# A change to a kernel

A Trainium2 kernel in raw Bass. Each change is traced through the code before it is run; then its result is given, and at the end why.

## The inputs

From the reference program:

~~~python
D_MODEL = 1024
BATCH = 1
SEQ = 1024
DEPTH = 2
GRID_W = 64
CTX_LEN = 256
HEAD_DIM = 64
HG_HEADS = 4
HG_DK = 64
HG_DV = 64
HG_CHUNK = 64
GQA_HEADS = 6
GQA_KV_HEADS = 2
NA_HEADS = 6
NA_KH_MAX = 8
NA_KW = 16
ATTN_BLOCK = 128
ROPE_THETA = 10000.0
NORM_EPS = 1e-6
N_MOD = 6
HG_W = HG_HEADS * HG_DV
GQA_W = GQA_HEADS * HEAD_DIM
GQA_KV_W = GQA_KV_HEADS * HEAD_DIM
NA_W = NA_HEADS * HEAD_DIM
MIX_W = HG_W + GQA_W + NA_W
IN_SIZES = (HG_W, HG_W, HG_W, HG_W, HG_W, GQA_W, GQA_KV_W, GQA_KV_W, NA_W, NA_W, NA_W)
IN_W = sum(IN_SIZES)
FFN_HIDDEN = ((8 * D_MODEL + 3 * 256 - 1) // (3 * 256)) * 256
DN_ALPHA = (2 * DEPTH) ** 0.25
DN_BETA = (8 * DEPTH) ** -0.25
kernel_name = 'hybrid_hgrn2_gqa_natten_deepnorm_dit'
_drawn_inputs = setup_inputs
def setup_inputs(seed: int = 0) -> dict:
    key = jax.random.key(seed)
    ks = jax.random.split(key, 17)
    f32 = jnp.float32
    def nrm(k, shape, s):
        return jax.random.normal(k, shape, f32) * s
    return {
        'x': nrm(ks[0], (BATCH, SEQ, D_MODEL), 1.0),
        'c': nrm(ks[1], (BATCH, D_MODEL), 1.0),
        'ctx': nrm(ks[2], (BATCH, CTX_LEN, D_MODEL), 1.0),
        'c_ctx': nrm(ks[3], (D_MODEL,), 1.0),
        'w_ada': nrm(ks[4], (DEPTH, D_MODEL, N_MOD * D_MODEL), 0.5 * D_MODEL ** -0.5),
        'b_ada': nrm(ks[5], (DEPTH, N_MOD * D_MODEL), 0.02),
        'w_in': nrm(ks[6], (DEPTH, D_MODEL, IN_W), D_MODEL ** -0.5),
        'hgrn_lb_logits': nrm(ks[7], (DEPTH, 2, HG_W), 1.0),
        'hgrn_norm': 1.0 + nrm(ks[8], (DEPTH, HG_DV), 0.02),
        'gqa_q_norm': 1.0 + nrm(ks[9], (DEPTH, HEAD_DIM), 0.02),
        'gqa_k_norm': 1.0 + nrm(ks[10], (DEPTH, HEAD_DIM), 0.02),
        'na_rpb': nrm(ks[11], (DEPTH, NA_HEADS, 2 * NA_KH_MAX - 1, 2 * NA_KW - 1), 0.1),
        'w_out': nrm(ks[12], (DEPTH, MIX_W, D_MODEL), DN_BETA * MIX_W ** -0.5),
        'w_ffn_in': nrm(ks[13], (DEPTH, D_MODEL, 2 * FFN_HIDDEN), D_MODEL ** -0.5),
        'w_ffn_out': nrm(ks[14], (DEPTH, FFN_HIDDEN, D_MODEL), DN_BETA * FFN_HIDDEN ** -0.5),
        'ln_g': 1.0 + nrm(ks[15], (DEPTH, 2, D_MODEL), 0.02),
        'ln_b': nrm(ks[16], (DEPTH, 2, D_MODEL), 0.02),
    }
def setup_inputs(seed=0):
    import zlib
    import numpy as np
    out = dict(_drawn_inputs(seed))
    spreads = {}
    factors = {'ctx': 6.798,
     'c_ctx': 3.203,
     'b_ada': 5.751,
     'hgrn_lb_logits': 8.0,
     'hgrn_norm': 43.927,
     'gqa_q_norm': 8.0,
     'gqa_k_norm': 8.0,
     'na_rpb': 64.0}
    for name, (base, spread) in spreads.items():
        noise = np.random.default_rng([zlib.crc32(name.encode()), seed]).standard_normal(out[name].shape)
        drawn = base * np.exp(spread * noise) if base else spread * noise
        out[name] = __import__('jax').numpy.asarray(drawn.astype(out[name].dtype))
    for name, factor in factors.items():
        out[name] = (out[name] * factor).astype(out[name].dtype)
    return out
~~~

## The kernel

This version passes the check below. Parts that the changes do not touch are left out, as marked.

~~~python
from contextlib import ExitStack
import concourse.bass as bass
from concourse import mybir
import numpy as np
F32 = mybir.dt.float32
F32R = mybir.dt.float32r
ALU = mybir.AluOpType
ACT = mybir.ActivationFunctionType
AX = mybir.AxisListType
P = 128
D = 1024
KB = D // P
SEQ, CTX = 1024, 256
NT = SEQ + CTX
TT = NT // P
DEPTH = 2
HD = 64
GRID_W = 64
# ... lines 19 to 30 left out
NEG = -1e30
HG_COL, GQ_COL, NA_COL = 0, 1280, 1920
CTX_QUERY_UNITS = (0, 1, 8, 9, 10, 11, 12, 15, 16, 17)
NA_KH, NA_KW = 8, 16
SLOTS = 14
MID = 9
# ... lines 37 to 41 left out
    def at(self, n):
        return n + self.base
    def done(self, n):
        self.base += n
# ... lines 46 to 57 left out
class Kernel:
    def __init__(self, nc, stack, a, out):
# ... lines 60 to 65 left out
        sb, dram = self.sb, self.dram
# ... lines 67 to 72 left out
        self.ident = sb(stack, "ident", [P, P])
# ... lines 74 to 87 left out
        self.psum = stack.enter_context(nc.psum_tensor("psum", [P, 8, 512], F32))
        self.set_a = self.psum[:, 0:3].rearrange("p a b -> p (a b)")
        self.set_b = self.psum[:, 3:6].rearrange("p a b -> p (a b)")
    def sb(self, stack, name, shape, dt=F32):
        self.tensors += 1
        return stack.enter_context(self.nc.sbuf_tensor(f"{name}_{self.tensors}", shape, dt))
    def dram(self, name, shape):
        return self.nc.dram_tensor(name, shape, F32, kind="Internal").ap()
    def sem(self, name):
        if name not in self.sems:
            self.sems[name] = Sem(self.nc, self.stack, name)
        return self.sems[name]
# ... lines 100 to 104 left out
        def sem(name):
            if name not in taken:
                taken[name] = self.spare.pop() if self.spare else Sem(self.nc, self.stack, f"stage_{name}_{self.stage_count()}")
                stack.callback(self.spare.append, taken[name])
            return taken[name]
        return sem
V_C, V_LNG, V_LNB, V_LBL, V_QN, V_KN, V_HN = 0, 16, 48, 80, 88, 90, 92
V_ROWS = 94
def setup(k):
    nc, a = k.nc, k.a
    with ExitStack() as st:
# ... lines 116 to 118 left out
        s_in, s_t, s_v, s_e, s_hm, s_hw = k.sem("rows_loaded"), k.sem("rows_turned"), k.sem("vec_step"), k.sem("lb_exp"), k.sem("head_mean"), k.sem("head_wide")
# ... lines 120 to 196 left out
        self.s_mm, self.s_v = k.sem("ada_mm"), k.sem("ada_out")
# ... lines 198 to 242 left out
    def done(self):
        for s, s_w in enumerate(self.s_w):
            s_w.done(16 * len(self.pieces[s::self.RING]))
        self.s_mm.done(len(self.pieces))
        self.s_v.done(self.steps)
class ModulationTiled(Modulation):
# ... lines 249 to 264 left out
    def copy(self, act, u):
        act.wait_ge(self.s_mm.h, self.s_mm.at(u + 1))
        if u >= 2:
            act.wait_ge(self.s_turned.h, self.s_turned.at(u - 1))
        self.k.nc.scalar.copy(self.rows[:, u % 2], self.k.psum[:, self.rows_bank, 0:self.W]).then_inc(self.s_copied.h, 1)
# ... lines 270 to 279 left out
    def done(self):
        super().done()
        self.s_copied.done(len(self.pieces))
        self.s_turned.done(len(self.pieces))
class ModulationRows(Modulation):
# ... lines 285 to 299 left out
    def copy(self, act, u):
        act.wait_ge(self.s_mm.h, self.s_mm.at(u + 1))
        self.k.nc.scalar.copy(self.rows[:, u], self.k.psum[:, self.bank, 0:self.W]).then_inc(self.s_copied.h, 1)
# ... lines 303 to 313 left out
    def done(self):
        super().done()
        self.s_copied.done(len(self.pieces))
        self.s_turned.done(1 if self.pieces else 0)
def turn_in(k, h_hi, h_lo, mod_ranges):
    nc = k.nc
    ROWS_IN = 4
    with ExitStack() as st:
# ... lines 322 to 328 left out
        s_t, s_x, s_m, s_hi, s_lo = (k.sem(x) for x in ("ln_turned", "ln_new_x", "ln_modulated", "ln_hi", "ln_lo"))
# ... lines 330 to 412 left out
        sem = k.stage_sems(stack)
# ... lines 414 to 417 left out
        self.s_z, self.s_r, self.s_pad, self.s_sk, self.s_b, self.s_m, self.s_cm, self.s_mid, self.s_st = (sem(x) for x in (
            "rpb_zero", "rpb_loaded", "rpb_padded", "rpb_skewed", "bias_loaded", "masks_loaded", "bias_masked", "bias_middle", "bias_stored"))
# ... lines 420 to 455 left out
    def done(self):
        self.s_z.done(1)
        for x in (self.s_r, self.s_pad, self.s_sk):
            x.done(16)
        self.s_m.done(32)
        self.s_b.done(12 * 16)
        self.s_cm.done(6)
        self.s_mid.done(6)
        self.s_st.done(6 * 16)
def linear(k, l, src, units, tokens, h_hi, h_lo, widths=None):
# ... lines 466 to 469 left out
    with ExitStack() as st:
# ... lines 471 to 474 left out
        s_hi, s_lo, s_mm, s_ev = (k.sem(x) for x in ("w_hi", "w_lo", "lin_products", "lin_out"))
        sets = (k.set_a, k.set_b)
        bias = BiasTables(k, l, st)
        stage = k.sb(st, "lin_stage", [P, 2, NT])
        s_st = [k.sem(f"lin_stored{s}") for s in range(2)]
        with nc.Block() as block:
# ... lines 481 to 547 left out
            def _(pe):
                pe.sem_inc(s_mm.h, 2)
                def unit(u, s, turn):
# ... lines 551 to 567 left out
def mix_out(k, l, tokens, h_hi, h_lo, y):
# ... lines 569 to 573 left out
    with ExitStack() as st:
        sem = k.stage_sems(st)
# ... lines 576 to 581 left out
        s_x, s_yhi, s_ylo, s_hi, s_lo, s_mm, s_ev = (sem(x) for x in (
            "residual_loaded", "mixed_hi", "mixed_lo", "out_w_hi", "out_w_lo", "out_products", "out_added"))
        sets = (k.set_a, k.set_b)
        with nc.Block() as block:
# ... lines 586 to 627 left out
            def _(dve):
# ... lines 629 to 631 left out
                def mixed(j):
                    dve.wait_ge(s_yhi.h, s_yhi.at(j + 1))
                    nc.vector.tensor_tensor(h_lo[:, j, 0:tokens], yin[:, j % RING, 0:tokens], h_hi[:, j, 0:tokens].bitcast(F32),
                                            ALU.subtract).then_inc(s_ylo.h, 1)
                def add(u):
# ... lines 637 to 654 left out
            def _(pe):
                for u in range(KB):
                    pe.wait_ge(s_lo.h, s_lo.at(u + 1))
# ... lines 658 to 673 left out
def residual_norm(k, l, sub, tokens, y, h_hi, h_lo, last, mod_ranges):
# ... lines 675 to 684 left out
    with ExitStack() as st:
        sem = k.stage_sems(st)
# ... lines 687 to 696 left out
        if last:
            s_x, s_t = sem("ln_new_x"), sem("ln_turned")
            s_row = [sem(f"rows_copied{t}") for t in range(TILES)]
            s_st = [sem(f"out_stored{s}") for s in range(2)]
        else:
            s_h, s_hi, s_lo, s_xa, s_xd = (sem(x) for x in ("ln_modulated", "ln_hi", "ln_lo", "ln_new_x_act", "ln_new_x_dve"))
# ... lines 703 to 709 left out
        def rows_copy(e, op, c, t):
            g = c * TILES + t
            e.wait_ge(s_t.h, s_t.at(g + 1))
            if g >= 2:
                e.wait_ge(s_st[g % 2].h, s_st[g % 2].at(16 * (g // 2)))
            op(rows_out[:, g % 2], k.psum[:, 4 + 2 * (g % 2):6 + 2 * (g % 2)].rearrange("p a b -> p (a b)")).then_inc(s_row[t].h, 1)
        with nc.Block() as block:
            @block.sync
            def _(sp):
                for u in range(min(mod.RING, n_m)):
                    mod.load(sp, u)
                for c in range(n_c):
# ... lines 722 to 725 left out
                    for t in range(TILES if last else 0):
                        g = c * TILES + t
                        sp.wait_ge(s_row[t].h, s_row[t].at(c + 1))
                        sp.dma_start(k.out[0, g * P:(g + 1) * P], rows_out[:, g % 2]).then_inc(s_st[g % 2].h, 16)
                if store:
                    sp.wait_ge(s_out.h, s_out.at(16 * n_c))
                if last:
                    for s in range(2):
                        sp.wait_ge(s_st[s].h, s_st[s].at(16 * n_c * TILES // 2))
            @block.scalar
            def _(act):
# ... lines 737 to 741 left out
                def root(c):
# ... lines 743 to 745 left out
                    nc.scalar.activation(rs[:, c % 2], k.psum[:, 2 + c % 2, 0:T], ACT.Sqrt, bias=k.eps_dn[:]).then_inc(s_root.h, 1)
                def modulated(c):
# ... lines 748 to 751 left out
                    if c >= 2:
                        act.wait_ge(s_lo.h, s_lo.at(c - 1))
                    for j in range(KB):
                        ins = nc.scalar.activation(hm[:, c % 2, j], y[:, j, c * T:(c + 1) * T], ACT.Identity,
                                                   bias=co[:, 1, j, m:m + 1], scale=co[:, 0, j, m:m + 1])
                    ins.then_inc(s_h.h, 1)
                def upper(c):
                    act.wait_ge(s_h.h, s_h.at(c + 1))
                    nc.scalar.copy(chunk(h_hi, c), hm[:, c % 2]).then_inc(s_hi.h, 1)
# ... lines 761 to 792 left out
            def _(pe):
# ... lines 794 to 806 left out
                def turn(c):
                    pe.wait_ge(s_x.h, s_x.at(c + 1))
                    for t in range(TILES):
# ... lines 810 to 815 left out
                        ins.then_inc(s_t.h, 1)
# ... lines 817 to 832 left out
            def _(dve):
                def centre(c):
                    dve.wait_ge(s_mu.h, s_mu.at(c + 1))
                    nc.vector.tensor_tensor(chunk(y, c), chunk(y, c), every_block(k.psum[:, c % 2, 0:T]), ALU.subtract).then_inc(s_zc.h, 1)
                def unit(c):
# ... lines 838 to 849 left out
                def lower(c):
                    dve.wait_ge(s_hi.h, s_hi.at(c + 1))
                    nc.vector.tensor_tensor(chunk(h_lo, c), hm[:, c % 2], chunk(h_hi, c).bitcast(F32), ALU.subtract).then_inc(s_lo.h, 1)
                if not last:
# ... lines 854 to 857 left out
                    nc.vector.tensor_tensor(co[:, 1], co[:, 1], shift, ALU.add).then_inc(s_co.h, 1)
# ... lines 859 to 881 left out
    else:
        for x in (s_h, s_hi, s_lo, s_xa, s_xd):
# ... lines 884 to 886 left out
def swiglu(k, l, tokens, h_hi, h_lo, y):
# ... lines 888 to 893 left out
    with ExitStack() as st:
# ... lines 895 to 905 left out
        s_hi = [k.sem(f"{x}_hi") for x in kinds]
        s_lo = [k.sem(f"{x}_lo") for x in kinds]
# ... lines 908 to 911 left out
        with nc.Block() as block:
            @block.sync
            def _(sp):
                def loads(j, first=False):
                    for n in range(3):
                        if not first:
                            sp.wait_ge(s_lo[n].h, s_lo[n].at(0) + j)
# ... lines 919 to 927 left out
            def _(act):
                def hi(n, j, first=False):
# ... lines 930 to 932 left out
                    nc.scalar.copy(w_hi[:, n], raw[:, n]).then_inc(s_hi[n].h, 1)
                def block_j(j, p, q, first=False, more=True):
# ... lines 935 to 944 left out
                    nc.scalar.copy(u_hi[:, q, 0:tokens], hid[:, 0:tokens]).then_inc(s_uhi.h, 1)
                    act.wait_ge(s_w[2].h, s_w[2].at(16) + j * 16)
                    nc.scalar.copy(d_hi[:, q], raw[:, 2]).then_inc(s_hi[2].h, 1)
# ... lines 948 to 957 left out
            def _(dve):
                def lo(n, j):
                    dve.wait_ge(s_hi[n].h, s_hi[n].at(1) + j)
                    nc.vector.tensor_tensor(w_lo[:, n], raw[:, n], w_hi[:, n].bitcast(F32), ALU.subtract).then_inc(s_lo[n].h, 1)
                def gather(p):
                    for o in range(KB):
                        dve.wait_ge(s_out.h, s_out.at(1 + o) + p * KB)
                        for m, t0, t1 in streams(tokens):
                            ins = nc.vector.scalar_tensor_tensor(out=y[:, o, t0:t1], in0=sets(o + 1)[:, t0:t1], scalar=gate[:, o, m:m + 1],
                                                                 in1=y[:, o, t0:t1], op0=ALU.mult, op1=ALU.add)
                        ins.then_inc(s_acc.h, 1)
                def block_j(j, q, before=None, first=False, more=True):
# ... lines 970 to 981 left out
                    nc.vector.tensor_tensor(u_lo[:, q, 0:tokens], hid[:, 0:tokens], u_hi[:, q, 0:tokens].bitcast(F32), ALU.subtract).then_inc(s_ulo.h, 1)
                    dve.wait_ge(s_hi[2].h, s_hi[2].at(1) + j)
                    nc.vector.tensor_tensor(d_lo[:, q], raw[:, 2], d_hi[:, q].bitcast(F32), ALU.subtract).then_inc(s_lo[2].h, 1)
# ... lines 985 to 997 left out
            def _(pe):
                def up(n, j):
                    pe.wait_ge(s_lo[n].h, s_lo[n].at(1) + j)
# ... lines 1001 to 1004 left out
                def down(p, last=False):
                    pe.wait_ge(s_lo[2].h, s_lo[2].at(2) + p * 2)
# ... lines 1007 to 1038 left out
    for n in range(3):
        for x in (s_hi, s_lo):
# ... lines 1041 to 1050 left out
def gqa_tiles(ctx):
    tiles = [(q, [(0, 0, 512), (512, 512, 512), (1024, 1024, 256)], [(t * P, P, t) for t in range(TT)], None)
             for q in range(SEQ // P)]
    return tiles + (ctx_tiles() if ctx else [])
def ctx_tiles():
    return [(q, [(0, SEQ, CTX)], [(i * P, P, SEQ // P + i) for i in range(CTX // P)], None)
            for q in range(SEQ // P, TT)]
def na_tiles(ctx):
    tiles = []
    for pair in range(ROWS // 2):
        k0, differ = window_start(pair)
        local = (NA_KH + differ) * GRID_W
        pieces = [(0, k0 * GRID_W, 512)] + [(512, (k0 + NA_KH) * GRID_W, GRID_W)] * differ + [(local, SEQ, CTX)]
        keys = [(i * P, P, k0 // 2 + i) for i in range(4)]
        keys += [(local + i * P, P, SEQ // P + i) for i in range(CTX // P)] + [(512, GRID_W, k0 // 2 + 4)] * differ
        slot = SLOTS if differ else k0 - 2 * pair + NA_KH - 2
        tiles.append((pair, pieces, keys, (local, slot)))
    return tiles + (ctx_tiles() if ctx else [])
def na_attention(k, l, ctx):
    nc = k.nc
    HEADS = 6
    tiles = na_tiles(ctx)
    n_t = len(tiles)
    N = HEADS * n_t
    n_q = max(t[0] for t in tiles) + 1
    tokens = n_q * P
    Q_BLOCK, K_BLOCK, V_BLOCK, Y_BLOCK = NA_COL // P, NA_COL // P + 3, NA_COL // P + 6, 5
    groups = []
    for n in range(N):
        keys = tiles[n % n_t][2]
# ... lines 1081 to 1087 stand in the diff
    n_s = (SLOTS + MID) * GRID_W
    with ExitStack() as st:
        sem = k.stage_sems(st)
        vraw = k.sb(st, "na_v_raw", [P, 3, NT])
        v6 = k.sb(st, "na_v", [P, TT, 3 * P])
        raw = k.sb(st, "na_qk", [P, 2, 2, NT])
        qst = k.sb(st, "na_q", [P, 2, NT], F32R)
# ... lines 1095 to 1100 stand in the diff
        nb = k.sb(st, "na_negmax", [P, 2])
        rsum = k.sb(st, "na_sum", [P, 2])
        rinv = k.sb(st, "na_inv", [P, 2])
# ... lines 1104 to 1111 stand in the diff
        def turned(x):
            return k.psum[:, 4 + x % 2]
        def out(n):
            return k.psum[:, 6 + n % 2, 0:HD]
        def y_banks(b):
            return (k.set_a, k.set_b)[b % 2][:, 0:tokens]
        low = slice(HD, P)
        with nc.Block() as block:
            @block.sync
            def _(sp):
                def head(h):
                    b, half = divmod(h, 2)
                    if h >= 2:
                        sp.wait_ge(s_lo.h, s_lo.at(h - 1))
                    for part in range(2):
                        rows = slice(part * HD, (part + 1) * HD)
                        mine = slice(half * HD, (half + 1) * HD)
                        sp.dma_start(raw[rows, half, 0], k.pj_dram[mine, Q_BLOCK + b]).then_inc(s_raw[half].h, 16)
# ... lines 1130 to 1141 stand in the diff
                for b in range(3):
                    if b % 2 == 0:
                        sp.wait_ge(s_yd.h, s_yd.at(b // 2 + 1))
                    else:
                        sp.wait_ge(s_ya.h, s_ya.at(1))
                    sp.dma_start(k.y_dram[:, Y_BLOCK + b, 0:tokens], yb[:, b]).then_inc(s_st.h, 16)
# ... lines 1148 to 1153 stand in the diff
                    nc.gpsimd.tensor_tensor(klo[:, half], raw[:, half, 1], khi[:, half].bitcast(F32), ALU.subtract)
                    nc.gpsimd.tensor_scalar(raw[:, half, 0], raw[:, half, 0], SCALE, None, ALU.mult).then_inc(s_qs.h, 1)
                    pool.wait_ge(s_qs.h, s_qs.at(h))
# ... lines 1157 to 1162 stand in the diff
                    if t >= 2:
                        pe.wait_ge(s_v.h, s_v.at(t - 1))
                    for b in range(3):
                        ins = nc.tensor.transpose(turned(t)[:, b * P:(b + 1) * P], vraw[:, b, t * P:(t + 1) * P], k.ident[:])
                    ins.then_inc(s_vt.h, 1)
                def scores(n):
                    h, t = n // n_t, tiles[n % n_t]
                    if n % n_t == 0:
                        pe.wait_ge(s_lo.h, s_lo.at(h + 1))
# ... lines 1172 to 1180 stand in the diff
                    if x == of_tile[n][0]:
                        pe.wait_ge(s_p.h, s_p.at(n + 1))
                    if x >= 2:
                        pe.wait_ge(s_pt.h, s_pt.at(x - 1))
                    for i, (col, rows, _) in enumerate(keys):
                        ins = nc.tensor.transpose(turned(x)[0:rows, i * P:(i + 1) * P], pr[:, n % 2, col:col + rows], k.ident[:])
                    ins.then_inc(s_t.h, 1)
                def product(x):
                    n, keys = groups[x]
                    h = n // n_t
                    if x == of_tile[n][0] and n >= 2:
                        pe.wait_ge(s_o.h, s_o.at(n - 1))
                    pe.wait_ge(s_pt.h, s_pt.at(x + 1))
                    for i, (_, rows, tile) in enumerate(keys):
                        ins = nc.tensor.matmul(out(n), pt[0:rows, x % 2, i * P:(i + 1) * P], v6[0:rows, tile, h * HD:(h + 1) * HD],
                                               start=x == of_tile[n][0] and i == 0, stop=x == of_tile[n][-1] and i == len(keys) - 1)
                    ins.then_inc(s_pv.h, 1)
                pe.wait_ge(s_vl.h, s_vl.at(48))
                for t in range(4):
                    values(t)
                scores(0)
                for t in range(4, TT):
                    values(t)
                scores(1)
                pe.wait_ge(s_v.h, s_v.at(TT))
                for x in range(n_g):
                    n = groups[x][0]
                    turn(x)
                    if x == of_tile[n][0] and n + 2 < N:
                        scores(n + 2)
                    if x:
                        product(x - 1)
                product(n_g - 1)
                for b in range(3):
                    if b == 2:
                        pe.wait_ge(s_yd.h, s_yd.at(1))
                    pe.wait_ge(s_o.h, s_o.at(N))
                    for q in range(n_q):
                        ins = nc.tensor.transpose(y_banks(b)[:, q * P:(q + 1) * P], o_n[:, b, q], k.ident[:])
                    ins.then_inc(s_yt.h, 1)
            @block.scalar
            def _(act):
                def stage(h):
                    half = h % 2
                    act.wait_ge(s_raw[half].h, s_raw[half].at(64 * (h // 2 + 1)))
                    if h >= 2:
# ... lines 1227 to 1232 stand in the diff
                    if n >= 2:
                        act.wait_ge(s_t.h, s_t.at(of_tile[n - 2][-1] + 1))
                    nc.scalar.activation(pr[:, n % 2, 0:width(t)], score(n)[:, 0:width(t)], ACT.Exp, bias=nb[:, n % 2:n % 2 + 1],
                                         accum_out=rsum[:, n % 2:n % 2 + 1]).then_inc(s_p.h, 1)
                def copy(x):
                    act.wait_ge(s_t.h, s_t.at(x + 1))
                    if x >= 2:
                        act.wait_ge(s_pv.h, s_pv.at(x - 1))
# ... lines 1241 to 1246 stand in the diff
                    nc.scalar.copy(v6[:, t], turned(t)[:, 0:3 * P]).then_inc(s_v.h, 1)
                probs(0)
                for n in range(N):
                    xs = of_tile[n]
                    copy(xs[0])
                    if n + 1 < N:
                        probs(n + 1)
                    for x in xs[1:]:
                        copy(x)
                    if n % n_t == 1 and n // n_t + 1 < HEADS:
                        stage(n // n_t + 1)
                act.wait_ge(s_yt.h, s_yt.at(2))
                nc.scalar.copy(yb[:, 1], y_banks(1)).then_inc(s_ya.h, 1)
# ... lines 1260 to 1274 stand in the diff
                def inverse(n):
                    dve.wait_ge(s_p.h, s_p.at(n + 1))
                    if n >= 2:
                        dve.wait_ge(s_o.h, s_o.at(n - 1))
                    nc.vector.reciprocal(rinv[:, n % 2:n % 2 + 1], rsum[:, n % 2:n % 2 + 1]).then_inc(s_ri.h, 1)
                def result(n):
                    b, half = divmod(n // n_t, 2)
                    dve.wait_ge(s_ri.h, s_ri.at(n + 1))
                    dve.wait_ge(s_pv.h, s_pv.at(of_tile[n][-1] + 1))
                    nc.vector.tensor_scalar(o_n[:, b, tiles[n % n_t][0], half * HD:(half + 1) * HD], out(n), rinv[:, n % 2:n % 2 + 1], None,
                                            ALU.mult).then_inc(s_o.h, 1)
                dve.wait_ge(s_hi.h, s_hi.at(1))
                nc.vector.scalar_tensor_tensor(out=qst[low, 0], in0=raw[low, 0, 0], scalar=SCALE, in1=qst[low, 0].bitcast(F32),
                                               op0=ALU.mult, op1=ALU.subtract)
                nc.vector.tensor_tensor(klo[:, 0], raw[:, 0, 1], khi[:, 0].bitcast(F32), ALU.subtract).then_inc(s_lo.h, 1)
                negmax(0)
                negmax(1)
                for n in range(N):
                    inverse(n)
                    if n + 2 < N:
                        negmax(n + 2)
                    result(n)
                for b in (0, 2):
                    dve.wait_ge(s_yt.h, s_yt.at(b + 1))
                    nc.vector.tensor_copy(yb[:, b], y_banks(b)).then_inc(s_yd.h, 1)
    for s in range(2):
        s_raw[s].done(3 * 64)
        s_bl[s].done(3 * 16)
# ... lines 1303 to 1314 stand in the diff
    s_yd.done(2)
    s_ya.done(1)
    s_st.done(48)
def gqa_attention(k, ctx, v2):
    nc = k.nc
    HEADS, PAIRS = 6, 3
    n_t = TT if ctx else SEQ // P
    tokens = n_t * P
    lat_chunks = [(0, 512), (512, 512)]
    key_chunks = [(0, 512), (512, 512), (1024, 256)]
    batches = [(0, 4), (4, 8)] + ([(8, 10)] if ctx else [])
    n_b = len(batches)
    def kv(h):
        return h // 3
    slot_of = {}
    for b in range(PAIRS):
        for kt in range(TT):
            for half in range(2):
                slot_of[("score", b, kt, half)] = len(slot_of)
            if kt == 0 and b:
                slot_of[("total", b - 1)] = len(slot_of)
        if ctx:
            slot_of[("ctx_score", b)] = len(slot_of)
            slot_of[("ctx_out", b)] = len(slot_of)
    slot_of[("total", PAIRS - 1)] = len(slot_of)
    n_slots = len(slot_of)
    with ExitStack() as st:
        sem = k.stage_sems(st)
# ... lines 1343 to 1350 left out
        pt = k.sb(st, "probs", [P, 3, 2, SEQ])
# ... lines 1352 to 1362 left out
        s_s, s_nb, s_hi2, s_lo2, s_mr, s_row = (sem(x) for x in (
            "scores", "score_negmax", "max_hi", "max_lo", "max_turned", "max_row"))
        s_u, s_p, s_pv, s_add, s_inv, s_o, s_cinv, s_co = (sem(x) for x in (
            "slot_written", "slot_read", "pv", "probs_added", "totals_inv", "out_done", "ctx_inv", "ctx_done"))
        s_st = [sem(f"stored{s}") for s in range(2)]
        def score_set(w):
            return (k.set_a, k.set_b)[w % 2]
        def slot(u):
# ... lines 1371 to 1379 left out
        with nc.Block() as block:
            @block.sync
            def _(sp):
# ... lines 1383 to 1396 left out
                for b in range(PAIRS):
                    sp.wait_ge(s_o.h, s_o.at(b + 1))
                    if ctx:
                        sp.wait_ge(s_co.h, s_co.at(b + 1))
                    sp.dma_start(k.y_dram[:, 2 + b, 0:tokens], yb[:, b % 2]).then_inc(s_st[b % 2].h, 16)
                sp.wait_ge(s_st[0].h, s_st[0].at(32))
                sp.wait_ge(s_st[1].h, s_st[1].at(16))
            @block.gpsimd
            def _(pool):
                pool.wait_ge(s_khi.h, s_khi.at(2))
                pool.wait_ge(s_klo.h, s_klo.at(1))
                nc.gpsimd.tensor_tensor(kx[0:HD, 1], kraw[0:HD, 1], khi[0:HD, 1].bitcast(F32), ALU.subtract).then_inc(s_klo.h, 1)
                low = slice(HD, P)
                for h in range(1, HEADS):
# ... lines 1411 to 1417 left out
                    nc.gpsimd.tensor_tensor(qs[low, h], qraw[low, h % 3, 0:tokens], qs[low, h].bitcast(F32), ALU.subtract).then_inc(s_qlo.h, 1)
            @block.scalar
            def _(act):
                def keys(v):
                    act.wait_ge(s_k[v].h, s_k[v].at(32))
                    nc.scalar.copy(khi[:, v], kraw[:, v]).then_inc(s_khi.h, 1)
                def queries(h):
# ... lines 1425 to 1427 left out
                    nc.scalar.copy(qm[0:HD, h], qs[0:HD, h].bitcast(F32)).then_inc(s_qm.h, 1)
                def rows(h):
                    for i, (t0, t1) in enumerate(batches):
                        n = h * n_b + i
                        act.wait_ge(s_mr.h, s_mr.at(n + 1))
                        nc.scalar.copy(qm[HD:HD + 2, h, t0 * P:t1 * P], k.psum[HD:HD + 2, 6 + n % 2, 0:(t1 - t0) * P]).then_inc(s_row.h, 1)
# ... lines 1434 to 1442 left out
                def take(u, dst, src, func=ACT.Exp):
                    act.wait_ge(s_u.h, s_u.at(u + 1))
                    nc.scalar.activation(dst, src, func).then_inc(s_p.h, 1)
                def total(b):
# ... lines 1447 to 1449 left out
                    take(u, tot[:], slot(u).rearrange("p a t -> p (a t)"), ACT.Copy)
                for b in range(PAIRS):
                    for kt in range(TT):
                        g = b * TT + kt
                        if g >= 3:
                            act.wait_ge(s_pv.h, s_pv.at(g - 2))
                            act.wait_ge(s_add.h, s_add.at(2 * adds(g - 3)))
                        for half in range(2):
                            u = slot_of[("score", b, kt, half)]
                            take(u, pt[:, g % 3, half], slot(u).rearrange("p a t -> p (a t)"))
                        if kt == 0 and b:
                            total(b - 1)
                    if ctx:
                        u = slot_of[("ctx_score", b)]
                        take(u, pc[:], slot(u))
# ... lines 1465 to 1467 left out
                        take(u, oc[:], slot(u)[:, :, 0:CTX], ACT.Copy)
                total(PAIRS - 1)
            @block.tensor
            def _(pe):
                def scores(w):
                    h, t = divmod(w, n_t)
# ... lines 1474 to 1480 left out
                    if w >= 2:
                        pe.wait_ge(s_nb.h, s_nb.at(w - 1))
# ... lines 1483 to 1487 left out
                    ins.then_inc(s_s.h, 1)
                def turn_max(h):
                    pe.wait_ge(s_lo2.h, s_lo2.at(h + 1))
                    for i, (t0, t1) in enumerate(batches):
# ... lines 1492 to 1494 left out
                        for t in range(t0, t1):
                            ins = nc.tensor.matmul(k.psum[HD:HD + 2, 6 + n % 2, (t - t0) * P:(t - t0 + 1) * P], nb2[:, h, t], k.ident[:], start=True, stop=True)
                        ins.then_inc(s_mr.h, 1)
                for w in range(HEADS * n_t):
                    scores(w)
                    if w % n_t == 3 and w >= n_t:
                        turn_max(w // n_t - 1)
                turn_max(HEADS - 1)
                pe.wait_ge(s_nb.h, s_nb.at(HEADS * n_t))
                def slot_free(u):
                    if u >= 2:
                        pe.wait_ge(s_p.h, s_p.at(u - 1))
                def turned_scores(b, kt, half):
                    h, u = 2 * b + half, slot_of[("score", b, kt, half)]
# ... lines 1509 to 1517 left out
                def products(b, kt):
                    pe.wait_ge(s_p.h, s_p.at(slot_of[("score", b, kt, 1)] + 1))
                    if b >= 2 and kt == 0:
                        pe.wait_ge(s_o.h, s_o.at(b - 1))
# ... lines 1522 to 1525 left out
                    ins.then_inc(s_pv.h, 1)
# ... lines 1527 to 1545 left out
                def ctx_products(b):
                    u = slot_of[("ctx_out", b)]
                    slot_free(u)
                    pe.wait_ge(s_p.h, s_p.at(slot_of[("ctx_score", b)] + 1))
# ... lines 1550 to 1572 left out
            def _(dve):
# ... lines 1574 to 1578 left out
                nc.vector.tensor_tensor(kx[0:HD, 0], kraw[0:HD, 0], khi[0:HD, 0].bitcast(F32), ALU.subtract).then_inc(s_klo.h, 1)
                dve.wait_ge(s_qhi.h, s_qhi.at(1))
                nc.vector.scalar_tensor_tensor(out=qs[low, 0], in0=qraw[low, 0, 0:tokens], scalar=SCALE, in1=qs[low, 0].bitcast(F32),
                                               op0=ALU.mult, op1=ALU.subtract).then_inc(s_qlo.h, 1)
                for w in range(HEADS * n_t):
                    h, t = divmod(w, n_t)
                    dve.wait_ge(s_s.h, s_s.at(w + 1))
                    nc.vector.tensor_reduce(nb[:, h, t:t + 1], score_set(w)[:, 0:width(t)], axis=AX.X, op=ALU.max, negate=True).then_inc(s_nb.h, 1)
                    if t == n_t - 1:
                        dve.wait_ge(s_nb.h, s_nb.at(w + 1))
                        nc.vector.tensor_copy(nb2[:, h, 0:n_t, 0].bitcast(F32R), nb[:, h, 0:n_t]).then_inc(s_hi2.h, 1)
                        dve.wait_ge(s_hi2.h, s_hi2.at(h + 1))
                        nc.vector.tensor_tensor(nb2[:, h, 0:n_t, 1], nb[:, h, 0:n_t], nb2[:, h, 0:n_t, 0], ALU.subtract).then_inc(s_lo2.h, 1)
                def finish(b):
                    dve.wait_ge(s_p.h, s_p.at(slot_of[("total", b)] + 1))
                    if b:
                        dve.wait_ge(s_o.h, s_o.at(b))
                    nc.vector.reciprocal(inv[:], tot[:]).then_inc(s_inv.h, 1)
                    dve.wait_ge(s_inv.h, s_inv.at(b + 1))
                    if b >= 2:
                        dve.wait_ge(s_st[b % 2].h, s_st[b % 2].at(16))
                    nc.vector.tensor_tensor(yb[:, b % 2, 0:SEQ].rearrange("p (a t) -> p a t", a=2), k.psum[:, out_banks(b):out_banks(b) + 2],
                                            inv[:].rearrange("p (a t) -> p a t", a=2), ALU.mult).then_inc(s_o.h, 1)
                def ctx_finish(b):
                    dve.wait_ge(s_p.h, s_p.at(slot_of[("ctx_out", b)] + 1))
                    nc.vector.reciprocal(oc[:, 1], oc[:, 1]).then_inc(s_cinv.h, 1)
                    dve.wait_ge(s_cinv.h, s_cinv.at(b + 1))
                    if b >= 2:
                        dve.wait_ge(s_st[b % 2].h, s_st[b % 2].at(16))
                    nc.vector.tensor_tensor(yb[:, b % 2, SEQ:NT], oc[:, 0], oc[:, 1], ALU.mult).then_inc(s_co.h, 1)
                for b in range(PAIRS):
                    for kt in range(1, TT):
                        g = b * TT + kt
                        for half in range(2):
                            dve.wait_ge(s_p.h, s_p.at(slot_of[("score", b, kt, half)] + 1))
# ... lines 1614 to 1619 left out
                            nc.vector.tensor_tensor(acc[:, half], first, pt[:, g % 3, half], ALU.add).then_inc(s_add.h, 1)
# ... lines 1621 to 1656 left out
def gqa_prepare(k, l, pj, v2, mod_ranges):
    nc = k.nc
    N = 4
    order = (3, 0, 1, 2)
    with ExitStack() as st:
        sem = k.stage_sems(st)
# ... lines 1663 to 1673 left out
        s_sq, s_ms, s_rt, s_rc, s_bl, s_bc, s_rg, s_ro, s_t1, s_t2, s_t3, s_q, s_qc, s_vt, s_v = (sem(x) for x in (
# ... lines 1675 to 1678 left out
        def gain(i):
            col = (V_QN if i < 3 else V_KN) + l
# ... lines 1681 to 1686 left out
        with nc.Block() as block:
# ... lines 1688 to 1702 left out
            def _(act):
# ... lines 1704 to 1706 left out
                for rows, c0, c1 in parts:
                    after(act, s_ms, 1)
                    nc.scalar.activation(inv[0:rows, c0:c1], k.psum[0:rows, 3, c0:c1], ACT.Sqrt, bias=k.eps[0:rows]).then_inc(s_rt.h, 1)
                for n, (t0, t1) in enumerate(batches):
                    after(act, s_vt, n + 1)
                    nc.scalar.copy(v2[:, t0:t1].rearrange("p t d -> p (t d)"), k.psum[:, n, 0:(t1 - t0) * P]).then_inc(s_v.h, 1)
# ... lines 1713 to 1715 left out
            def _(pe):
# ... lines 1717 to 1722 left out
                def widen(n):
# ... lines 1724 to 1727 left out
                    ins.then_inc(s_bl.h, 1)
# ... lines 1729 to 1737 left out
                for n, (t0, t1) in enumerate(batches):
                    for t in range(t0, t1):
                        ins = nc.tensor.transpose(k.psum[:, n, (t - t0) * P:(t - t0 + 1) * P], pj[:, 4, t * P:(t + 1) * P], k.ident[:])
                    ins.then_inc(s_vt.h, 1)
# ... lines 1742 to 1810 left out
def hgrn(k, l, ctx, mod_ranges):
    nc = k.nc
    N = 2 * NT
    NC = NT // CHUNK
# ... lines 1815 to 1820 left out
    with ExitStack() as st:
        sem = k.stage_sems(st)
# ... lines 1823 to 1828 left out
        at = k.sb(st, "att_hg", [P, 2, 2 * TT, CHUNK])
# ... lines 1830 to 1835 left out
        s_mk, s_msk, s_sig, s_f, s_k, s_q, s_qi, s_t = (sem(x) for x in (
# ... lines 1837 to 1839 left out
        s_vt, s_vc, s_sc, s_dg, s_ev = (sem(x) for x in ("hv_turned", "hv_copied", "scores", "diagonal_out", "level_out"))
        s_kt, s_ka, s_kv, s_ds, s_st, s_pv, s_po = (sem(x) for x in (
            "kd_turned", "kd_copied_act", "kd_copied_dve", "state_add", "state_new", "pv", "pv_out"))
        s_os, s_oa, s_sq, s_ms, s_ln, s_rs, s_sg, s_y1, s_y, s_yd = (sem(x) for x in (
# ... lines 1844 to 1888 left out
        with nc.Block() as block:
# ... lines 1890 to 1971 left out
            def _(dve):
# ... lines 1973 to 1997 left out
                def out(lvl):
                    for n, (p0, p1) in enumerate(sets):
                        cnt = (lvl + 1) * n_sets + n
# ... lines 2001 to 2005 left out
                        slot, ne = cnt % 3, 2 * (p1 - p0)
# ... lines 2007 to 2043 left out
                for i in range(NC - 1):
                    for d in range(2):
# ... lines 2046 to 2050 left out
                        add = k.psum[:, bank, 0:P].rearrange("p (b v) -> p b v", b=2)
                        if i == 0:
                            ins = nc.vector.tensor_copy(state[d][:, 1], add)
                        else:
                            for blk in range(2):
                                col = d * 2 * NC + blk * NC + c
# ... lines 2057 to 2089 left out
            def _(pe):
# ... lines 2091 to 2098 left out
                def scores(step, n):
                    p0, p1 = sets[n]
                    cnt = step * n_sets + n
# ... lines 2102 to 2104 left out
                    slot = cnt % 3
# ... lines 2106 to 2280 left out
def constants():
# ... lines 2282 to 2311 left out
    col = np.where((kc >= start) & (kc < start + NA_KW), 0.0, NEG).astype(np.float32)
# ... lines 2313 to 2329 left out
~~~

## The check

Each version is built for the chip and then run in the instruction-level simulator with its race detector on. The run must end, and the outputs must be finite and agree with the reference within bounds. A version can fail by a data race, a semaphore race, a deadlock, NaN or inf, wrong values, a read of memory that it has not written, or a refusal by the build. The simulator fills memory that was never written with NaN and refuses most reads of bytes that still belong to an earlier tile.

## Change 1, to the kernel above

~~~diff
--- before.py
+++ after.py
@@ -1081,7 +1081,6 @@
         groups += [(n, keys[i:i + 4]) for i in range(0, len(keys), 4)]
     n_g = len(groups)
     of_tile = [[x for x in range(n_g) if groups[x][0] == n] for n in range(N)]
-    biased = [sum(tiles[i % n_t][3] is not None for i in range(n + 1)) for n in range(N)]
     def width(t):
         return t[1][-1][0] + t[1][-1][2]
     wide = max(width(t) for t in tiles)
@@ -1095,6 +1094,9 @@
         khi = k.sb(st, "na_khi", [P, 2, NT], F32R)
         klo = k.sb(st, "na_klo", [P, 2, NT], F32R)
         bt = k.sb(st, "na_bias", [P, 2, n_s])
+        b_hi = k.sb(st, "na_bias_hi", [P, 2, n_s], F32R)
+        b_lo = k.sb(st, "na_bias_lo", [P, 2, n_s], F32R)
+        unit = k.sb(st, "na_unit", [P, P], F32R)
         pr = k.sb(st, "na_p", [P, 2, wide])
         pt = k.sb(st, "na_pt", [P, 2, 512])
         o_n = k.sb(st, "na_o", [P, 3, n_q, P])
@@ -1104,8 +1106,8 @@
         yb = k.sb(st, "na_y", [P, 3, tokens])
         s_raw = [sem(f"qk_loaded{s}") for s in range(2)]
         s_bl = [sem(f"bias_loaded{s}") for s in range(2)]
-        (s_vl, s_vt, s_v, s_hi, s_qs, s_lo, s_s, s_b, s_nb, s_p, s_t, s_pt, s_pv, s_ri, s_o, s_yt, s_yd, s_ya, s_st) = (sem(x) for x in (
-            "v_loaded", "v_turned", "v_copied", "head_hi", "q_scaled", "head_lo", "scores", "bias_added", "negmax", "probs", "p_turned",
+        (s_vl, s_vt, s_v, s_hi, s_qs, s_lo, s_s, s_unit, s_bhi, s_blo, s_nb, s_p, s_t, s_pt, s_pv, s_ri, s_o, s_yt, s_yd, s_ya, s_st) = (sem(x) for x in (
+            "v_loaded", "v_turned", "v_copied", "head_hi", "q_scaled", "head_lo", "scores", "unit_copied", "bias_hi", "bias_lo", "negmax", "probs", "p_turned",
             "pt_copied", "pv", "sum_inv", "o_done", "y_turned", "y_copied_dve", "y_copied_act", "y_stored"))
         def score(n):
             return k.psum[:, 2 * (n % 2):2 * (n % 2) + 2].rearrange("p a b -> p (a b)")
@@ -1130,12 +1132,12 @@
                         sp.dma_start(raw[rows, half, 1], k.pj_dram[mine, K_BLOCK + b]).then_inc(s_raw[half].h, 16)
                 def bias(h):
                     if h >= 2:
-                        sp.wait_ge(s_b.h, s_b.at(biased[(h - 1) * n_t - 1]))
+                        sp.wait_ge(s_blo.h, s_blo.at(h - 1))
                     sp.dma_start(bt[:, h % 2], k.bias_dram[:, h]).then_inc(s_bl[h % 2].h, 16)
                 head(0)
+                bias(0)
                 for i in range(3):
                     sp.dma_start(vraw[:, i], k.pj_dram[:, V_BLOCK + i]).then_inc(s_vl.h, 16)
-                bias(0)
                 for h in range(1, HEADS):
                     head(h)
                     bias(h)
@@ -1148,6 +1150,12 @@
                 sp.wait_ge(s_st.h, s_st.at(48))
             @block.gpsimd
             def _(pool):
+                def bias(h):
+                    pool.wait_ge(s_bhi.h, s_bhi.at(h + 1))
+                    if h:
+                        pool.wait_ge(s_lo.h, s_lo.at(h + 1))
+                    nc.gpsimd.tensor_tensor(b_lo[:, h % 2], bt[:, h % 2], b_hi[:, h % 2].bitcast(F32), ALU.subtract).then_inc(s_blo.h, 1)
+                bias(0)
                 for h in range(1, HEADS):
                     half = h % 2
                     pool.wait_ge(s_hi.h, s_hi.at(h + 1))
@@ -1157,6 +1165,7 @@
                     if h == 1:
                         pool.wait_ge(s_lo.h, s_lo.at(1))
                     nc.gpsimd.tensor_tensor(qst[low, half], raw[low, half, 0], qst[low, half].bitcast(F32), ALU.subtract).then_inc(s_lo.h, 1)
+                    bias(h)
             @block.tensor
             def _(pe):
                 def values(t):
@@ -1172,9 +1181,17 @@
                     if n >= 2:
                         pe.wait_ge(s_p.h, s_p.at(n - 1))
                     q = qst[:, h % 2, t[0] * P:(t[0] + 1) * P]
+                    local, slot = t[3] if t[3] else (0, 0)
+                    if local and n % n_t == 0:
+                        pe.wait_ge(s_unit.h, s_unit.at(1))
+                        pe.wait_ge(s_blo.h, s_blo.at(h + 1))
                     for col, tok, cnt in t[1]:
                         nc.tensor.matmul(score(n)[:, col:col + cnt], q, khi[:, h % 2, tok:tok + cnt], start=True, stop=False)
-                        ins = nc.tensor.matmul(score(n)[:, col:col + cnt], q, klo[:, h % 2, tok:tok + cnt], start=False, stop=True)
+                        ins = nc.tensor.matmul(score(n)[:, col:col + cnt], q, klo[:, h % 2, tok:tok + cnt], start=False, stop=col >= local)
+                        if col < local:
+                            at = slot * GRID_W + col
+                            nc.tensor.matmul(score(n)[:, col:col + cnt], unit[:], b_hi[:, h % 2, at:at + cnt], start=False, stop=False)
+                            ins = nc.tensor.matmul(score(n)[:, col:col + cnt], unit[:], b_lo[:, h % 2, at:at + cnt], start=False, stop=True)
                     ins.then_inc(s_s.h, 1)
                 def turn(x):
                     n, keys = groups[x]
@@ -1227,6 +1244,8 @@
                         act.wait_ge(s_s.h, s_s.at((h - 1) * n_t))
                     nc.scalar.mul(qst[:, half], raw[:, half, 0], SCALE)
                     nc.scalar.copy(khi[:, half], raw[:, half, 1]).then_inc(s_hi.h, 1)
+                    act.wait_ge(s_bl[half].h, s_bl[half].at(16 * (h // 2 + 1)))
+                    nc.scalar.copy(b_hi[:, half], bt[:, half]).then_inc(s_bhi.h, 1)
                 def probs(n):
                     t = tiles[n % n_t]
                     act.wait_ge(s_nb.h, s_nb.at(n + 1))
@@ -1241,6 +1260,7 @@
                     for c0, c1, rows in spans(groups[x][1]):
                         ins = nc.scalar.copy(pt[0:rows, x % 2, c0:c1], turned(x)[0:rows, c0:c1])
                     ins.then_inc(s_pt.h, 1)
+                nc.scalar.copy(unit[:], k.ident[:]).then_inc(s_unit.h, 1)
                 stage(0)
                 for t in range(TT):
                     act.wait_ge(s_vt.h, s_vt.at(t + 1))
@@ -1260,15 +1280,8 @@
             @block.vector
             def _(dve):
                 def negmax(n):
-                    h, t = n // n_t, tiles[n % n_t]
+                    t = tiles[n % n_t]
                     dve.wait_ge(s_s.h, s_s.at(n + 1))
-                    if t[3]:
-                        local, slot = t[3]
-                        if n % n_t == 0:
-                            dve.wait_ge(s_bl[h % 2].h, s_bl[h % 2].at(16 * (h // 2 + 1)))
-                        nc.vector.tensor_tensor(score(n)[:, 0:local], score(n)[:, 0:local], bt[:, h % 2, slot * GRID_W:slot * GRID_W + local],
-                                                ALU.add).then_inc(s_b.h, 1)
-                        dve.wait_ge(s_b.h, s_b.at(biased[n]))
                     if n >= 2:
                         dve.wait_ge(s_p.h, s_p.at(n - 1))
                     nc.vector.tensor_reduce(nb[:, n % 2:n % 2 + 1], score(n)[:, 0:width(t)], axis=AX.X, op=ALU.max, negate=True).then_inc(s_nb.h, 1)
@@ -1303,12 +1316,12 @@
     s_vl.done(48)
     for x in (s_vt, s_v):
         x.done(TT)
-    for x in (s_hi, s_lo):
+    for x in (s_hi, s_lo, s_bhi, s_blo):
         x.done(HEADS)
     s_qs.done(HEADS - 1)
     for x in (s_s, s_nb, s_p, s_ri, s_o):
         x.done(N)
-    s_b.done(biased[-1])
+    s_unit.done(1)
     for x in (s_t, s_pt, s_pv):
         x.done(n_g)
     s_yt.done(3)
~~~

### Trace

1. Hunks in order.
 - `biased` is removed.
 - `b_hi`, `b_lo` `[P, 2, n_s]` and `unit` `[P, P]` are added, all F32R.
 - Semaphore `s_b` goes; `s_unit`, `s_bhi`, `s_blo` come.
 - SP: `bias(h)` waits on `s_blo`, and `bias(0)` moves ahead of the V loads.
 - Pool: a new `bias(h)` writes `b_lo`.
 - PE: two more matmuls per biased piece, into score banks 0-3.
 - ACT: `stage` copies `bt` to `b_hi`; one copy fills `unit`.
 - DVE: the in-place bias add in PSUM and its waits leave `negmax`.
 - Epilogue: `done` for the new semaphores.

2. Does the matmul give the same indices as the old add? The old slice was `bt[:, h % 2, slot * GRID_W:slot * GRID_W + local]` onto score columns 0 to `local`. The new one takes `at = slot * GRID_W + col` for `cnt` columns. With `differ` = 0: local 512, one piece (0, 512), and columns slot*64 to slot*64+512. With `differ` = 1: slot 14, pieces at 896..1408 and 1408..1472, and n_s = 23*64 = 1472, so it ends exactly. Pair 0 with k0 = 0 has slot 6, columns 384..896. The context piece has col = local, so it gets no bias. `lhsT.T @ rhs` with an identity gives row p of the bias on partition p, the query row, as the add did.

3. Are the accumulation groups sound? Piece (0, 512): `start=True`, `klo` with stop False (0 >= 512 is false), `b_hi`, then `b_lo` with stop True. With `differ`, piece 512 (64 columns) and piece 576 (256 columns) share the second bank of the set. The second `start=True` clears that bank's written bits, but the 512 piece has all four of its matmuls behind it, and data is not cleared. The Trainium skill's PSUM page says a `first_mm` clears bits, not data; only a later accumulation onto the first group would be harmed, and there is none. A context tile has `(0, 0)`, so `col >= 0` stops at `klo`. No piece crosses a bank: 0..512, 512..576, 576..832. The last `ins` is the context piece's `klo` matmul, and matmuls complete in program order, so `s_s` covers the set.

4. Could 0 times a mask value give NaN? `NEG = -1e30` is finite, and even a sum of two is far below the fp32 limit. `b_hi` is the rounded value, `b_lo` the difference, at most a small fraction of it. Zero times either is 0; one times each sums back to the bias. Masked scores stay near -1e30 and `Exp` after subtracting the row maximum gives 0. Every bias row and column is consumed by some tile (slots 0 to 13 by the edge windows, 14 to 22 by the middle one), as it was by the old elementwise add. The identity is exact in F32R. For ordinary biases the hi/lo pair keeps the same kind of precision as `khi`/`klo`.

5. Operand legality. PE reads F32R from SBUF with at most 512 moving columns, both operands F32R. ACT copies SBUF to SBUF. Pool reads `bt` and `b_hi` in SBUF and writes `b_lo` in SBUF; no PSUM. All shapes are `[128, 1472]`.

6. Start-up, is there a cycle? SP issues `head(0)`, `bias(0)`, V loads, with no waits. ACT: `unit`, then `stage(0)` waits `s_raw[0]` 64, emits `s_hi` 1, waits `s_bl[0]` 16, emits `s_bhi` 1. Pool `bias(0)` waits `s_bhi` 1 and emits `s_blo` 1. DVE waits `s_hi` 1 and emits `s_lo` 1. PE does values 0-3 after `s_vl` 48; ACT's copies follow `stage(0)`, which depends on nothing from PE. `scores(0)` then meets `s_lo` 1, `s_unit` 1, `s_blo` 1. Open.

7. Head 1. `stage(1)` runs in ACT's loop at n = 1. It needs `s_raw[1]` 64 and `s_bl[1]` 16; SP's `head(1)` and `bias(1)` do not wait. Pool then scales, emits `s_lo` 2, waits for its own `s_lo` 2, and with `s_bhi` 2 emits `s_blo` 2. PE needs these at n = n_t, issued in the turn of n_t-2, far past n = 1. ACT's `stage(1)` awaits nothing from that turn.

8. Head 2, the first reuse, and a middle trip. SP `head(2)` waits `s_lo` 1; `bias(2)` waits `s_blo` 1, meaning Pool has read `bt[0]`. ACT's read of `bt[0]` precedes that through `s_bhi` 1. `stage(2)` at n = n_t+1 waits `s_s` n_t, so all head 0 scores are finished and PE has finished `b_hi[0]` and `b_lo[0]`. Pool's read of `b_hi[0]` precedes those scores through `s_blo` 1. Pool's overwrite of `b_lo[0]` waits `s_bhi` 3, which is behind that same `s_s` wait. Last trip, h = 5: SP waits `s_blo` 4, ACT waits `s_s` 4*n_t, Pool waits `s_bhi` 6. Same chain, no cycle.

9. Can two DMAs fill one `s_bl` wait? ACT waits `s_bl[half]` for 16*(h//2+1). The next DMA on that slot, `bias(h+2)`, waits `s_blo` h+1, which needs `s_bhi` h+1, which ACT emits after the wait. Only one is in flight. `s_lo` has DVE's increment first and Pool waits for it at h = 1, so its order stands.

10. Pool's neighbours. The Trainium skill's GPSIMD page warns that consecutive Pool instructions are no barrier between Q7 cores. `b_lo` is not read by the preceding or following Pool instruction, and partitions match. The `s_lo` wait additionally separates it from the preceding subtraction.

11. The removed DVE block. `negmax` keeps `s_s` n+1 before the reduction and `s_p` n-1 before reusing `nb`. The removed wait ordered DVE's PSUM write before its own read, and that write no longer exists. PE writes the next score in those banks only after `s_p` n-1, and `probs` comes after `s_nb`. So no bank is shared at one time. `s_p` to `s_nb` also covers the DVE read.

12. Counts. `s_bhi`: six stages, `done(6)`. `s_blo`: 1 + 5 = 6. `s_unit`: 1. `s_bl` stays at 48 each. No remaining printed line names `s_b` or `biased`.

13. Space. Known stage bytes per partition with context: 15360 + 15360 + 20480 + 3*10240 + 3*11776 + 512 + 6656 + 4096 + 15360 + 15360 + 24 = 159256. The growth is 24064. Usable is about 212992, leaving 53736 for tensors held outside; their allocation lines are left out, so no overflow is shown. Semaphores come from a reused spare list; na uses 25, fewer than `hgrn` names.

14. Weighing. The riskiest new access is ACT's overwrite of `b_hi[:, half]` while PE might read head h-2; `act.wait_ge(s_s.h, s_s.at((h - 1) * n_t))` closes it. Order, values, counts and groups hold; unseen persistent space is the main residual doubt. A pass is forecast.

Verdict before the run: it passes the check (chance of passing: 88 in 100).

### Result

The version passed the check. It also gave the right result on a Trainium2 chip.

## Why change 1 passed

A near version failed with a data race:

~~~text
RaceCondition: Serialization hazard (Pool instruction with Q7 core 0 reading SBUF partitions 64-79 then Pool instruction with Q7 core 4 reading SBUF partitions 64-79): the earlier instruction is Pool instruction #60 and engine Pool is only synchronized with Pool instructions through #59 when the current instruction issues; two Q7 cores both reading, or both writing, the same 16 SBUF partitions at the same time can corrupt data and hang the Pool engine (seen on trn2 hardware). Make the Pool engine wait for the earlier instruction's completion before it issues the current one.
Earlier instruction:
[cut]
~~~

From that version to this one:

~~~diff
--- before.py
+++ after.py
@@ -1153,4 +1153,6 @@
                 def bias(h):
                     pool.wait_ge(s_bhi.h, s_bhi.at(h + 1))
+                    if h:
+                        pool.wait_ge(s_lo.h, s_lo.at(h + 1))
                     nc.gpsimd.tensor_tensor(b_lo[:, h % 2], bt[:, h % 2], b_hi[:, h % 2].bitcast(F32), ALU.subtract).then_inc(s_blo.h, 1)
                 bias(0)
~~~

The riskiest new access is Pool's `bias(h)`. It reads `bt[:, h % 2]` and `b_hi[:, h % 2]` on all 128 partitions, straight after the subtraction on `qst[low, half]`, which starts at partition 64.

Q7 cores are counted from the operand's start partition. In the `low` subtraction core 0 therefore serves partitions 64-79; in the full-height bias subtraction core 4 does. The message states the deciding rule: two Q7 cores both reading, or both writing, the same 16 partitions at once are a hazard, so Pool must wait for the earlier instruction's completion. That is exactly its pair, core 0 and then core 4 on partitions 64-79. The earlier one, "Pool instruction #60", is likely a `low` subtraction, since those start at 64.

The near version had only `pool.wait_ge(s_bhi.h, s_bhi.at(h + 1))`, an ACT increment that does not follow the `low` subtraction. The added `pool.wait_ge(s_lo.h, s_lo.at(h + 1))` waits for the increment attached to that subtraction: DVE gives the first and Pool one per later head, so h + 1 includes it. For h = 0 no Pool instruction of this block comes before.

The bias values hold too: the identity matmuls add `b_hi` and `b_lo` before the piece's group stops, and `s_s` keeps ACT from overwriting `b_hi` early.

The trace in hindsight. The forecast was right. The reuse chain in step 8 and the groups in step 3 hold. Step 10 found the `s_lo` wait but closed the risk on a false ground: "partitions match". The preceding subtraction uses `low`, partitions 64 to 127, while `bias` covers 0 to 127, so core 0 and then core 4 meet on 64-79. The wait called additional is the necessary one.

Step 12 is false in "No remaining printed line names `s_b`": `BiasTables` still names its own `self.s_b`. Step 13's sum, 159256, and growth, 24064, recount correctly; the outside tensors rested on left-out lines, and the result settles that they fit. Step 4's bias contents also rested on left-out lines; finite, correct outputs settle that. Step 5's "All shapes are `[128, 1472]`" is false for `unit`, which is `[P, P]`, and for the matmul operands; it holds only for the bias copy and the bias subtraction, and nothing else rested on it.

To carry over. When a Pool instruction is added beside another whose operands start at a different partition, map Q7 cores from each start and require a wait on the earlier one's completion wherever different cores meet on the same 16 partitions.
